# A change to a kernel

A Trainium2 kernel in Tile. Each change is traced through the code before it is run; then its result is given, and at the end why.

## The inputs

From the reference program:

~~~python
D_MODEL = 1024
BATCH = 1
SEQ = 256
DEPTH = 2
N_HEADS = 16
HEAD_DIM = 64
N_KV_HEADS = 4
ROT_DIM = HEAD_DIM // 4
ROPE_THETA = 500000.0
MOBA_BLOCK = 256
MOBA_TOPK = 3
MOBA_QCHUNK = 32
WINDOW = 128
D_FF = 2816
CONV_W = 3
N_A = DEPTH // 2
N_B = DEPTH - N_A
EPS = 1e-6
NEG = -1e30
DEPTH_2 = 1
CHUNK = 64
A_HEADS = 8
A_DK = 128
A_DV = 256
CONV_W_2 = 4
B_HEADS = 4
B_DK = 256
B_DV = 512
ROPE_BASE = 10000.0
D_FF_2 = 4 * D_MODEL
A_QK = A_HEADS * A_DK
A_V = A_HEADS * A_DV
B_QK = B_HEADS * B_DK
B_V = B_HEADS * B_DV
IN_SIZES = (A_QK, A_QK, A_V, A_V, A_HEADS, A_HEADS, B_QK, B_QK, B_V, B_V, D_MODEL, D_MODEL)
D_IN = sum(IN_SIZES)
_drawn_inputs = setup_inputs
def setup_inputs(seed=0):
    out = dict(first_inputs(seed))
    for name, value in second_inputs(seed + 1).items():
        if name != "x":
            out[name + "_2"] = value
    return out
def setup_inputs(seed=0):
    import zlib
    import numpy as np
    out = dict(_drawn_inputs(seed))
    spreads = {}
    factors = {'attn_norm': 8.0, 'kv_norm': 8.0, 'sinks_b': 46.691, 'ffn_norm': 2.977, 'conv_b': 5.948}
    for name, (base, spread) in spreads.items():
        noise = np.random.default_rng([zlib.crc32(name.encode()), seed]).standard_normal(out[name].shape)
        drawn = base * np.exp(spread * noise) if base else spread * noise
        out[name] = __import__('jax').numpy.asarray(drawn.astype(out[name].dtype))
    for name, factor in factors.items():
        out[name] = (out[name] * factor).astype(out[name].dtype)
    return out
~~~

## The kernel

This version passes the check below. Parts that the changes do not touch are left out, as marked.

~~~python
from contextlib import ExitStack
import numpy as np
import concourse.bass as bass
import concourse.tile as tile
from concourse import mybir
from concourse._compat import with_exitstack
F32 = mybir.dt.float32
F32R = mybir.dt.float32r
BF = mybir.dt.bfloat16
I32 = mybir.dt.int32
U8 = mybir.dt.uint8
AF = mybir.ActivationFunctionType
OP = mybir.AluOpType
def pause(n):
    for _ in range(n):
        yield
T = 256
D = 1024
EPS = 1e-6
LEVELS = 5
LA = 3
HB = 6
RAW = 4
N_RN = (0, 1, 1, 5)
N_SY = (0, 6, 4, 4, 3)
N_STAT = (0, 3, 5, 2, 5)
N_AD0 = (4, 0, 0, 0, 0, 0, 0, 2)
N_AD1 = (3, 2, 1, 3, 0, 0, 2, 0)
N_CONV4 = (0, 1, 2, 2)
N_M1 = (1, 1, 2, 3)
MAGIC = 12582912.0
GAP_X, GAP_W = 112, 112
SWAP = list(range(8, 16)) + list(range(8)) + list(range(16, 32))
QB_HEADS = [(p, 4 + p) for p in range(4)] + [(8 + p, 12 + p) for p in range(4)]
PRM = [("g_attn0", 8), ("g_attn1", 8), ("g_kv", 8), ("g_ffn0", 8), ("g_ffn1", 8), ("g_fin", 8),
       ("g_mixpre", 8), ("g_mixpost", 8), ("g_mlppre", 8),
       ("cw0", 132), ("cw1", 132), ("cb0", 44), ("cb1", 44), ("conv_a", 128),
       ("norm_a", 2), ("norm_b", 16), ("a_log", 8), ("dt_bias", 8), ("sinks", 16),
       ("invf", 1), ("sgn", 1)]
CST = [("ident", 128), ("le", 128), ("gt", 128), ("decw", 4 * 256), ("cosb", 256), ("sinb", 256)]
def offsets(spec):
    out, o = {}, 0
    for n, w in spec:
        out[n] = (o, o + w)
        o += w
    return out, o
PRM_O, PRM_N = offsets(PRM)
CST_O, CST_N = offsets(CST)
PRM_A = PRM_O["cw0"][0]
CST_A = CST_O["decw"][0]
@with_exitstack
def body(ctx: ExitStack, tc: tile.TileContext, a):
    nc = tc.nc
    V, S, PE, G = nc.vector, nc.scalar, nc.tensor, nc.gpsimd
    ctx.enter_context(tc.manual_schedule())
    one = ctx.enter_context(tc.tile_pool(name="one", bufs=1))
    wk = ctx.enter_context(tc.tile_pool(name="wk", bufs=2))
    ps = ctx.enter_context(tc.tile_pool(name="ps", bufs=1, space=bass.MemoryType.PSUM))
    def T1(shape, dt=F32, name=None):
        return one.tile(shape, dt, name=name)
    def TW(shape, tag, bufs=2, dt=F32):
        return wk.tile(shape, dt, name=tag, tag=tag, bufs=bufs)
    side = {"n": 0, "dbusy": False}
    taken = {"w": [], "s": [], "d": []}
    BANKS = {"w": 2, "s": 2, "d": 4}
    def PT(tag="side"):
        if tag == "side":
            age = {t: taken[t][-BANKS[t]] if len(taken[t]) >= BANKS[t] else 0 for t in "sd"}
            tag = "s" if side["dbusy"] or deferred or age["s"] <= age["d"] else "d"
        side["n"] += 1
        taken[tag].append(side["n"])
        return ps.tile([128, 512], F32, name="ps_" + tag, tag=tag, bufs=BANKS[tag])
    xT = T1([128, 8, T], name="xT")
    T1([128, GAP_X], name="gap")
    TW([128, GAP_W], "gap", 1)
    XH, XL = T1([128, 8, T], F32R, "XH"), T1([128, 8, T], F32R, "XL")
    OH, OL = T1([128, 16, T], F32R, "OH"), T1([128, 16, T], F32R, "OL")
    REG = T1([128, 4096], name="REG")
    prm, cst = T1([128, PRM_N], name="prm"), T1([128, CST_N], name="cst")
    lvl = T1([128, LEVELS, 32], U8, "lvl")
    def P_(n, i=None):
        lo, hi = PRM_O[n]
        return prm[:, lo:hi] if i is None else prm[:, lo + i:lo + i + 1]
    def C_(n):
        lo, hi = CST_O[n]
        return cst[:, lo:hi]
    nc.scalar.dma_start(prm[:, :PRM_A], a["prm"][:, :PRM_A])
    def load_x(b):
        nc.sync.dma_start(xT[:, 2 * b:2 * b + 2], a["x"][:, 2 * b:2 * b + 2])
    load_x(0)
    ident = C_("ident")
    ones = T1([128, 1], name="ones")
    V.memset(ones, 1.0)
    warm = T1([128, 1], name="warm")
    S.copy(warm, ones)
    mhalf = T1([128, 16], name="mhalf")
    V.memset(mhalf, -0.5)
    half = T1([128, 2], name="half")
    V.memset(half, 0.5)
    EPS2 = T1([128, 2], name="EPS2")
    V.memset(EPS2, EPS)
    def bc(ap, n):
        return ap[:, None, :].to_broadcast([ap.shape[0], n, ap.shape[1]])
    def v2(t):
        return t.rearrange("p (a b) -> p a b", a=2)
    def mm(out, lhsT, rhs, start, stop):
        PE.matmul(out, lhsT, rhs, start=start, stop=stop, skip_group_check=True)
    def cp(eng, out, in_, scale=None):
        if eng == "S":
            S.activation(out, in_, AF.Copy, scale=scale) if scale is not None else S.copy(out, in_)
        elif scale is None:
            V.tensor_copy(out, in_)
        else:
            V.tensor_scalar(out, in_, scale, None, op0=OP.mult)
    def tr(out, in_):
        PE.transpose(out, in_, ident)
    chunks, pieces, halves = [], [], []
    raws = {}
    parts = {}
    state = {"dma": 0, "hi": 0, "lo": 0, "part": 0}
    where, last_of = {}, []
    deferred = []
    class Chunk:
        def __init__(self, src, cols, npieces, mm, pre=None, post=None):
            self.src, self.cols, self.np, self.mm = src, cols, npieces, mm
            self.pre, self.post = pre, post or {}
            self.bank = None
            self.g = min(2, npieces)
    def add(ck):
        ck.i = len(chunks)
        chunks.append(ck)
        return ck
    def order():
        for ck in chunks:
            pieces.extend((ck, s) for s in range(ck.np))
            halves.extend((ck, s) for s in range(0, ck.np, ck.g))
        where.update({(ck.i, s + j): n for n, (ck, s) in enumerate(halves) for j in range(ck.g)})
        last_of.extend([0] * len(halves))
        for i, (ck, s) in enumerate(pieces):
            last_of[where[ck.i, s]] = i
    def emit_dma(n):
        ck, s = halves[n]
        w = ck.cols // ck.np * ck.g
        raws[n] = TW([128, 1024], "raw", RAW)
        c = s * ck.cols // ck.np
        nc.sync.dma_start(raws[n][:, :w], ck.src[:, c:c + w])
    def emit_hi(n):
        ck, s = halves[n]
        w = ck.cols // ck.np * ck.g
        hi = TW([128, 1024], "hi", LA + 1, F32R)
        S.activation(hi[:, :w], raws[n][:, :w], AF.Copy)
        parts[n] = [hi, w]
    def emit_lo(n, c):
        hi, w = parts[n][:2]
        if c == 0:
            parts[n].append(TW([128, 1024], "lo", LA + 1, F32R))
        lo = parts[n][2]
        c = slice(c, min(c + 512, w))
        V.tensor_tensor(lo[:, c], raws[n][:, c], hi[:, c].bitcast(F32), op=OP.subtract)
        if c.stop < w:
            return c.stop
        raws.pop(n)
        parts[n] = (hi, lo)
        return 0
    def load_w():
        emit_dma(state["dma"])
        state["dma"] += 1
    def ahead(i):
        while state["dma"] < len(halves) and state["dma"] < state["lo"] + RAW:
            load_w()
        done = False
        if state["lo"] < state["hi"]:
            state["part"] = emit_lo(state["lo"], state["part"])
            done = True
            if state["part"]:
                return True
            state["lo"] += 1
        if state["hi"] < len(halves) and (state["hi"] < LA + 1 or last_of[state["hi"] - LA - 1] < i):
            emit_hi(state["hi"])
            state["hi"] += 1
            done = True
        return done
    def weights(i, ck, s):
        n = where[ck.i, s]
        while state["lo"] < n or state["lo"] == n and state["part"] <= s % ck.g * 512:
            assert ahead(i - 1)
        hi, lo = parts[n][0], parts[n][-1]
        w = ck.cols // ck.np
        c = slice(s % ck.g * w, s % ck.g * w + w)
        if last_of[n] == i:
            del parts[n]
        return hi[:, c], lo[:, c]
    active, running, used = [], [], {}
    def start(gen):
        active.append(gen)
        return gen
    def step(gen):
        running.append(gen)
        try:
            next(gen)
        except StopIteration:
            active.remove(gen)
        running.pop()
    def others():
        for g in list(active):
            if g in active and g not in running:
                step(g)
    def drain(gen):
        while gen in active:
            step(gen)
    RING = {"y": 2, "qk": 3, "qn": 2, "v": 4, "zg": 4, "DD": 2, "nLT": 2, "AT": 2, "z": 1}
    def hold(shape, tag):
        while used.get(tag, 0) >= RING[tag]:
            others()
        used[tag] = used.get(tag, 0) + 1
        if tag == "z":
            return REG[:, 3072:4096].rearrange("p (h t c) -> p h t c", h=2, t=2)
        return TW(shape, tag, RING[tag])
    def free(*tags):
        for t in tags:
            used[t] -= 1
    def wbank(more=0):
        if len(deferred) + more >= 6:
            drain(cur["stat"])
            late()
        return PT("w" if len(deferred) + more < 2 else "d")
    def waiting():
        return cur["stat"] in active or cur.get("kv") in active
    def late(n=99):
        while deferred and n:
            deferred.pop(0)()
            n -= 1
    def wpost(post):
        def f(bank):
            if waiting():
                deferred.append(lambda: post(bank))
            else:
                late()
                post(bank)
        return f
    def drain_all():
        while active:
            others()
    def products(todo, xl_last=False):
        for j in (0, 2, 1) if xl_last else (0, 1, 2):
            for o, a0, a1, b0, b1, first, last in todo:
                mm(o, *((a0, b0), (a0, b1), (a1, b0))[j], first and j == 0, last and j == 2)
    def W_chunk(src, xs, post, pre=None, bank=None):
        def m(ck, s, hi, lo):
            xh, xl = xs
            if s == 0:
                ck.bank = PT(bank) if bank else wbank()
            todo = []
            for kk in range(2):
                k = 2 * s + kk
                for f in range(2):
                    c = slice(kk * 256 + f * 128, kk * 256 + f * 128 + 128)
                    todo.append((ck.bank[:, f * T:(f + 1) * T], hi[:, c], lo[:, c], xh[:, k], xl[:, k], k == 0 and f == 0, k == 7))
            products(todo, s == 0 and 0)
        return add(Chunk(src, 2048, 4, m, pre, {3: lambda ck: wpost(post)(ck.bank)}))
    def X_chunk(src, xs, post, pre=None):
        def m(ck, s, hi, lo):
            xh, xl = xs
            if s == 0:
                ck.bank = wbank()
            todo = []
            for kk in range(2):
                k = 2 * s + kk
                for t in range(2):
                    c = slice(kk * T, kk * T + T)
                    tt = slice(t * 128, t * 128 + 128)
                    todo.append((ck.bank[:, t * T:(t + 1) * T], xh[:, k, tt], xl[:, k, tt], hi[:, c], lo[:, c], k == 0 and t == 0, k == 7))
            products(todo, True)
        return add(Chunk(src, 2048, 4, m, pre, {3: lambda ck: wpost(post)(ck.bank)}))
    def N_chunk(src, xs, n, post):
        def m(ck, s, hi, lo):
            xh, xl = xs
            ck.bank = PT("d")
            o = ck.bank[:n, :T]
            for k in range(8):
                c = slice(k * n, k * n + n)
                mm(o, hi[:, c], xh[:, k], k == 0, False)
                mm(o, hi[:, c], xl[:, k], False, False)
                mm(o, lo[:, c], xh[:, k], False, k == 7)
        return add(Chunk(src, 8 * n, 1, m, None, {0: lambda ck: wpost(post)(ck.bank)}))
    class DGroup:
        pass
    def D_chunk(grp, src, c, n, ops, post=None, pre=None, done=None):
        def m(ck, s, hi, lo):
            if c == 0:
                if s == 0:
                    if deferred:
                        drain(cur["stat"])
                        late()
                    grp.banks = [None] * 4
                    side["dbusy"] = True
                grp.banks[s] = PT("d")
            todo = []
            for kk in range(2):
                for f in range(2):
                    w = slice(kk * 256 + f * 128, kk * 256 + f * 128 + 128)
                    todo.append((grp.banks[s][:, f * T:(f + 1) * T], hi[:, w], lo[:, w], *ops(2 * c + kk),
                                 c == 0 and kk == 0 and f == 0, c == n - 1 and kk == 1))
            products(todo)
        p = {}
        def dpost(s):
            if s == 3:
                side["dbusy"] = False
            post(s, grp.banks[s])
        if c == n - 1:
            for s in range(4):
                p[s] = (lambda s: lambda ck: dpost(s))(s)
        elif done is not None:
            p[3] = lambda ck: done(c)
        return add(Chunk(src, 2048, 4, m, pre, p))
    def D_tail(grp, src, n, ops, post, pre=None):
        for j in range(2):
            def m(ck, s, hi, lo, j=j):
                bank = grp.banks[2 * j + s // 2]
                todo = []
                for kk in range(2):
                    for f in range(2):
                        w = slice(kk * 256 + f * 128, kk * 256 + f * 128 + 128)
                        todo.append((bank[:, f * T:(f + 1) * T], hi[:, w], lo[:, w],
                                     *ops(2 * (n - 2) + 2 * (s % 2) + kk), False, s % 2 == 1 and kk == 1))
                products(todo)
            def dpost(b):
                if b == 3:
                    side["dbusy"] = False
                post(b, grp.banks[b])
            add(Chunk(src[j], 2048, 4, m, pre if j == 0 else None,
                      {1: lambda ck, j=j: dpost(2 * j), 3: lambda ck, j=j: dpost(2 * j + 1)}))
    def W_pair(src, xs, posts):
        xh, xl = xs
        banks = []
        def mk(j):
            def m(ck, s, hi, lo):
                k = 4 * j + s
                if k == 0:
                    banks.extend([wbank(), wbank(1)])
                todo = []
                for g in range(2):
                    for f in range(2):
                        c = slice(g * 256 + f * 128, g * 256 + f * 128 + 128)
                        todo.append((banks[g][:, f * T:(f + 1) * T], hi[:, c], lo[:, c], xh[:, k], xl[:, k],
                                     k == 0 and f == 0, k == 7))
                products(todo, k == 0)
            return m
        def done(ck):
            for g in range(2):
                wpost(posts[g])(banks[g])
        add(Chunk(src[0], 2048, 4, mk(0)))
        add(Chunk(src[1], 2048, 4, mk(1), None, {3: done}))
    def X_pair(src, xs, posts):
        xh, xl = xs
        banks = []
        def mk(j):
            def m(ck, s, hi, lo):
                k = 4 * j + s
                if k == 0:
                    banks.extend([wbank(), wbank(1)])
                todo = []
                for t in range(2):
                    tt = slice(t * 128, t * 128 + 128)
                    todo.append((banks[t], xh[:, k, tt], xl[:, k, tt], hi, lo, k == 0, k == 7))
                products(todo, True)
            return m
        def done(ck):
            for t in range(2):
                wpost(posts[t])(banks[t])
        add(Chunk(src[0], 2048, 4, mk(0)))
        add(Chunk(src[1], 2048, 4, mk(1), None, {3: done}))
    def slots(t):
        return OH[:, t % 16], OL[:, t % 16]
    def split_gain(k, g, hi, lo):
        S.activation(hi, xT[:, k], AF.Copy, scale=g)
        V.scalar_tensor_tensor(lo, xT[:, k], g, hi.bitcast(F32), op0=OP.mult, op1=OP.subtract)
    def split(src, hi, lo):
        S.activation(hi, src, AF.Copy)
        yield
        V.tensor_tensor(lo, src, hi.bitcast(F32), op=OP.subtract)
    class Norm:
        def __init__(self, tag="nacc"):
            self.acc, self.tag = None, tag
        def room(self, b):
            if b == 0:
                self.acc = TW([128, 512], self.tag, RING.get(self.tag, 1))
                return self.acc
            return TW([128, 512], "sq")
        def feed(self, b, sq):
            if b in (1, 2):
                V.tensor_tensor(self.acc, self.acc, sq, op=OP.add)
            if b == 2:
                V.tensor_tensor(self.acc[:, :T], self.acc[:, :T], self.acc[:, T:], op=OP.add)
            self.sq = sq
        def sums(self, out):
            sum_ch(out, [self.acc[:, :T], self.sq[:, :T], self.sq[:, T:]])
    def sum_ch(out, parts):
        for t in range(2):
            for j in range(0, 128, 32):
                for i, x in enumerate(parts):
                    c = t * 128 + j
                    mm(out[j:j + 32, t:t + 1], x[:, c:c + 32], ones, i == 0, i == len(parts) - 1)
    def square(src, sq=None):
        if sq is None:
            sq = TW([128, 512], "sq")
        S.activation(sq, src, AF.Square)
        return sq
    def rows(tok, n, bank):
        for t in range(n):
            tr(bank[:, t * 128:t * 128 + 128], tok[:, t:t + 1].to_broadcast([128, 128]))
    RB = T1([128, T], name="RB")
    RTOK = T1([128, 2], name="RTOK")
    def renorm():
        xn = {}
        def lo(k):
            V.tensor_tensor(XL[:, k:k + 2], xn[k], XH[:, k:k + 2].bitcast(F32), op=OP.subtract)
            free("qn")
        for k in range(0, 8, 2):
            yield from pause(N_RN[k // 2])
            xn[k] = hold([128, 2, T], "qn")
            V.tensor_tensor(xn[k], TG[:, k:k + 2], bc(RB, 2), op=OP.mult)
            S.activation(XH[:, k:k + 2], xn[k], AF.Copy)
            if k:
                lo(k - 2)
        lo(6)
    def stat(norm):
        ni[0] += 1
        n = ni[0]
        yield from pause(N_SY[n])
        p = PT("s")
        norm.sums(p)
        m = TW([128, 2], "tok2", 4)
        V.tensor_scalar(m, p[:, :2], 1.0 / D, EPS, op0=OP.mult, op1=OP.add)
        G.tensor_tensor(RTOK, m, mhalf[:, :2], op=OP.pow)
        yield from pause(N_STAT[n])
        p = PT("s")
        rows(RTOK, 2, p)
        S.copy(RB, p[:, :T])
    cur = {}
    ni = [0]
    CT, ST = T1([128, T], name="CT"), T1([128, T], name="ST")
    CR, SR = T1([128, T], name="CR"), T1([128, T], name="SR")
    def angles():
        posi, kq, pf, ang = SR.bitcast(I32), CR, CT, ST
        yield from pause(4)
        c1 = 6.28125
        c2 = float(np.float32(np.round((2 * np.pi - c1) * 2 ** 20) / 2 ** 20))
        c3 = float(np.float32(2 * np.pi - c1 - c2))
        pi = float(np.float32(3.1415925))
        V.tensor_copy(pf, posi)
        V.tensor_scalar(ang, pf, P_("invf"), None, op0=OP.mult)
        yield from pause(4)
        V.tensor_scalar(kq, ang, float(np.float32(0.15915494309189535)), MAGIC, op0=OP.mult, op1=OP.add)
        V.tensor_scalar(kq, kq, MAGIC, None, op0=OP.subtract)
        yield from pause(4)
        for c in (c1, c2, c3):
            V.scalar_tensor_tensor(ang, kq, -c, ang, op0=OP.mult, op1=OP.add)
        V.tensor_scalar(ang, ang, -pi, pi, op0=OP.max, op1=OP.min)
        V.scalar_tensor_tensor(pf, ang, -1.0, ang, op0=OP.mult, op1=OP.max)
        V.tensor_scalar(pf, pf, -1.0, float(np.float32(np.pi / 2)), op0=OP.mult, op1=OP.add)
        yield from pause(3)
        S.activation(CT, pf, AF.Sin)
        S.activation(ST, ang, AF.Sin)
        yield from pause(3)
        V.tensor_scalar(ST, ST, P_("sgn"), None, op0=OP.mult)
        masks2()
    def rope_rows():
        V.tensor_tensor(CR, CT, RB, op=OP.mult)
        V.tensor_tensor(SR, ST, RB, op=OP.mult)
    def rope(bank, out, C, S_):
        sw, t1 = TW([128, 512], "u"), TW([128, 512], "y")
        V.stream_shuffle(sw, bank, mask=SWAP)
        V.tensor_tensor(v2(t1), v2(bank), bc(C, 2), op=OP.mult)
        V.tensor_tensor(v2(sw), v2(sw), bc(S_, 2), op=OP.mult)
        V.tensor_tensor(out, v2(t1), v2(sw), op=OP.add)
    MF, MW = T1([128, 256], BF, "MF"), T1([128, 256], BF, "MW")
    identb = T1([128, 128], BF, "identb")
    maskB = MW[:, 0:128]
    def masks2():
        t = TW([128, T], "e")
        V.tensor_tensor(t[:, :128], C_("le"), ident, op=OP.subtract)
        V.memset(MF[:, :128], 0.0)
        for m in (MF, MW):
            V.tensor_scalar(m[:, 128:], t[:, :128], -1e30, None, op0=OP.mult)
        V.tensor_tensor(t[:, 128:], C_("gt"), ident, op=OP.add)
        V.tensor_scalar(maskB, t[:, 128:], -1e30, None, op0=OP.mult)
        V.tensor_copy(identb, ident)
        for o in BLOCKS:
            V.tensor_copy(ident32[o], ident[o, o])
        for t in FULL:
            G.memset(t[0], 0.0)
            G.memset(t[1], 0.0)
    def attend(q, k, v, slot, window=False, sink=None, delay=0, done=False):
        yield from pause(delay + 1)
        mx = TW([128, 4], "mx", 4)
        nm = TW([128, 4], "nm", 4)
        sums = TW([128, 4], "sums", 4)
        e = [TW([128, 384], "h", HB) for _ in range(2)]
        qbs = ((0, slice(0, 128), MW[:, 128:256]), (1, slice(128, 384), MW if window else MF))
        for h in range(2):
            r = slice(64 * h, 64 * h + 64)
            b = PT()
            mm(b[:, 0:128], q[r, 0:128], k[r, 0:128], True, False)
            mm(b[:, 128:384], q[r, 128:256], k[r, 0:256], True, False)
            for qb, c, m in qbs:
                i = 2 * h + qb
                V.tensor_tensor_reduce(e[h][:, c], b[:, c], m, 0.125, -3e38 if sink is None else P_("sinks", sink + h),
                                       op0=OP.add, op1=OP.max, accum_out=mx[:, i:i + 1])
        if done:
            free("qk")
        V.tensor_scalar(nm, mx, -1.0, None, op0=OP.mult)
        for h in range(2):
            for qb, c, _ in qbs:
                i = 2 * h + qb
                S.activation(e[h][:, c], e[h][:, c], AF.Exp, bias=nm[:, i:i + 1], accum_out=sums[:, i:i + 1])
        if sink is not None:
            es = TW([128, 4], "es", 4)
            for h in range(2):
                S.activation(es[:, 2 * h:2 * h + 2], nm[:, 2 * h:2 * h + 2], AF.Exp,
                             bias=P_("sinks", sink + h))
        yield from pause(2)
        if sink is not None:
            V.tensor_tensor(sums, sums, es, op=OP.add)
        ri = TW([128, 4], "ri", 4)
        V.reciprocal(ri, sums)
        for h in range(2):
            for qb, c in ((0, slice(0, 128)), (1, slice(128, 384))):
                i = 2 * h + qb
                cp("V", e[h][:, c], e[h][:, c], ri[:, i:i + 1])
        yield from pause(1)
        pT = [TW([128, 384], "h", HB) for _ in range(2)]
        for h in range(2):
            b = PT()
            for i in range(3):
                tr(b[:, i * 128:i * 128 + 128], e[h][:, i * 128:i * 128 + 128])
            cp("S", pT[h], b[:, :384])
        yield from pause(1)
        b = PT()
        for h in range(2):
            o = slice(64 * h, 64 * h + 64)
            mm(b[o, 0:256], v(0, h), pT[h][:, 0:256], True, False)
            mm(b[o, 128:256], v(1, h), pT[h][:, 256:384], False, True)
        o = TW([128, T], "e")
        cp("S", o, b[:, :T])
        yield from split(o, *slots(slot))
    VA = REG[:, 0:2048].rearrange("p (t c) -> p t c", t=2)
    xs0 = (XH, XL)
    xsR = (OH[:, 8:16], OL[:, 8:16])
    TG = REG[:, 2048:4096].rearrange("p (k t) -> p k t", k=8)
    fed = {}
    def feed_x(b, g, xs, norm, norm2=None, g2=None, first=False):
        s = slice(2 * b, 2 * b + 2)
        for k in (2 * b, 2 * b + 1):
            cp("V" if first else "V", TG[:, k], xT[:, k], g[:, k:k + 1])
        S.activation(xs[0][:, s], TG[:, s], AF.Copy)
        if not first:
            sq = square(xT[:, s], norm.room(b))
        if norm2:
            sq2 = norm2.room(b)
            for i in range(2):
                S.activation(sq2[:, i * T:i * T + T], xT[:, 2 * b + i], AF.Square, scale=g2[:, 2 * b + i:2 * b + i + 1])
        if first:
            yield
        else:
            yield from pause(3)
        V.tensor_tensor(xs[1][:, s], TG[:, s], xs[0][:, s].bitcast(F32), op=OP.subtract)
        if first:
            yield
            sq = square(xT[:, s], norm.room(b))
        norm.feed(b, sq)
        if norm2:
            norm2.feed(b, sq2)
    def feed(b, *p, **kw):
        fed[b] = start(feed_x(b, *p, **kw))
        step(fed[b])
    def start_stat(norm):
        cur["stat"] = start(stat(norm))
    n0 = Norm()
    def v0_pair(t):
        return lambda bank: cp("S", VA[:, t, 0:512], bank, RTOK[:, t:t + 1])
    def v0_post(c):
        def f(bank):
            for t in range(2):
                S.activation(VA[:, t, c * 256:c * 256 + 256], bank[:, t * T:t * T + T], AF.Copy,
                             scale=RTOK[:, t:t + 1])
        return f
    att = {}
    def qk0_post(j):
        def f(bank):
            if j == 0:
                drain(cur["ang"])
                rope_rows()
            qk = hold([128, 2, T], "qk")
            rope(bank, qk, CR, SR)
            att[j] = start(attend(qk[:, 0], qk[:, 1],
                                  lambda t, h: VA[:, t, j * 128 + h * 64:j * 128 + h * 64 + 64],
                                  j, delay=N_AD0[j], done=True))
        return f
    X_pair(a["wv0p"], xsR, [v0_pair(t) for t in range(2)])
    for c in range(2, 4):
        X_chunk(a["wv0"][c - 2], xsR, v0_post(c))
    for j in range(8):
        W_chunk(a["wqk0"][j], xsR, qk0_post(j))
    def resid(norm, s, bank, gain):
        V.tensor_tensor(xT[:, 2 * s:2 * s + 2], xT[:, 2 * s:2 * s + 2], v2(bank), op=OP.add)
        feed(s, P_(gain), xsR, norm)
        if s == 3:
            start_stat(norm)
    def o_post(norm, gain):
        return lambda s, bank: resid(norm, s, bank, gain)
    def need(*js):
        def f():
            for j in js:
                while j not in att:
                    others()
                drain(att[j])
        return f
    g0 = DGroup()
    nf0 = Norm()
    for c in range(2):
        D_chunk(g0, a["wo0"][c], c, 4, slots, None, need(2 * c, 2 * c + 1))
    D_tail(g0, a["wo0t"], 4, slots, o_post(nf0, "g_ffn0"), need(4, 5, 6, 7))
    def evac(u, bank, raw):
        if raw:
            V.tensor_tensor(u, v2(bank), bc(RB, 2), op=OP.mult)
        else:
            cp("S", u, v2(bank))
    def tables():
        lvli = REG[:, 0:LEVELS * 32].bitcast(I32)
        nc.scalar.dma_start(lvli, a["lvl"])
        nc.scalar.dma_start(cst[:, CST_A:], a["cst"][:, CST_A:])
        def cast():
            yield from pause(40)
            V.tensor_copy(lvl.rearrange("p a b -> p (a b)"), lvli)
        start(cast())
    def ffn(l, dpost):
        cw, cb = "cw%d" % l, "cb%d" % l
        tasks = {}
        def act(j, bank):
            u = TW([128, 2, T], "u")
            y = hold([128, 2, T], "y")
            evac(u, bank, True)
            for i in range(2):
                t = j + 22 * i
                S.activation(y[:, i], u[:, i], AF.Identity, bias=P_(cb, t), scale=P_(cw, 3 * t + 2))
            yield from pause(2)
            for s in (1, 2):
                for i in range(2):
                    V.scalar_tensor_tensor(y[:, i, s:], u[:, i, :T - s], P_(cw, 3 * (j + 22 * i) + 2 - s),
                                           y[:, i, s:], op0=OP.mult, op1=OP.add)
            sg = TW([128, T], "e")
            S.activation(sg, y[:, 0], AF.Silu)
            yield from pause(2)
            V.tensor_tensor(sg, sg, y[:, 1], op=OP.mult)
            free("y")
            yield from split(sg, *slots(j % 8))
        def post(j):
            def f(bank):
                tasks[j] = start(act(j, bank))
                step(tasks[j])
            return f
        def pre(c):
            def f():
                drain(tasks[2 * c])
                drain(tasks[2 * c + 1])
            return f
        grp = DGroup()
        def dchunk(c):
            D_chunk(grp, a["wd%d" % l][c], c, 11, lambda t: slots(t % 8), None, pre(c))
        W_pair(a["wu%dp" % l], xsR, [post(0), post(1)])
        if l == 0:
            chunks[-2].pre = tables
        for j in range(2, 22):
            W_chunk(a["wu%d" % l][j - 2], xsR, post(j))
            if j % 2 == 1 and j >= 5:
                dchunk((j - 5) // 2)
        def last():
            pre(9)()
            pre(10)()
        D_tail(grp, a["wd%dt" % l], 11, lambda t: slots(t % 8), dpost, last)
    n1 = Norm()
    def ffn0_post(s, bank):
        def second():
            yield from ()
            for k in range(8):
                split_gain(k, P_("g_kv", k), XH[:, k], XL[:, k])
        resid(n1, s, bank, "g_attn1")
        if s == 3:
            cur["kv"] = start(second())
    ffn(0, ffn0_post)
    KB, VB = [REG[:, 2048 + 512 * i:2560 + 512 * i].rearrange("p (a t) -> p a t", a=2) for i in range(2)]
    def k1_post(bank):
        rope(bank, KB, CR, SR)
    def v1_post(bank):
        for t in range(2):
            cp("V", VB[:, t], bank[:, t * T:t * T + T], RTOK[:, t:t + 1])
    def q1_task(c, bank):
        q = hold([128, 2, T], "qk")
        rope(bank, q, CR, SR)
        while not kready:
            yield
        for i in range(2):
            p = 2 * c + i
            kt = p // 4
            att[p] = start(attend(q[:, i], KB[:, kt],
                                  (lambda kt: lambda t, h: VB[:, t, (2 * kt + h) * 64:(2 * kt + h) * 64 + 64])(kt),
                                  p, True, 2 * p, N_AD1[p], i == 1))
    kready = []
    def q1_post(c):
        def f(bank):
            if c == 0:
                rope_rows()
            step(start(q1_task(c, bank)))
        return f
    def kv1_post(bank):
        k1_post(bank)
        kready.append(1)
    W_pair(a["wq1p"], xsR, [q1_post(c) for c in range(2)])
    W_chunk(a["wk1"][0], xs0, kv1_post)
    X_chunk(a["wv1"][0], xs0, v1_post)
    for c in range(2, 4):
# ... lines 723 to 728 left out
    GF = T1([128, 8], name="GF")
# ... lines 730 to 750 left out
    def resid2(s, bank):
        if s == 0:
            V.tensor_tensor(GF, P_("g_fin"), P_("g_mixpre"), op=OP.mult)
        V.tensor_tensor(xT[:, 2 * s:2 * s + 2], xT[:, 2 * s:2 * s + 2], v2(bank), op=OP.add)
        feed(s, GF, xsR, na, nb, P_("g_fin"))
        if s == 3:
            cur["stat"] = start(stat2())
    ffn(1, resid2)
    DEC = REG[:, 0:8 * 384].rearrange("p (h c) -> p h c", h=8)
    BETA, NBETA = T1([128, 2, 8], name="BETA"), T1([128, 2, 8], name="NBETA")
    GG = T1([128, 2, 8], name="GG")
    x1done = {}
    def x1_task():
        for k in range(8):
            yield from pause(12)
            V.scalar_tensor_tensor(xT[:, k], xT[:, k], P_("g_fin", k), RB1, op0=OP.mult, op1=OP.mult)
# ... lines 767 to 803 left out
        def spread(h):
            gx = TW([128, 2, 128], "e")
            for t in range(2):
                V.tensor_scalar(gx[:, t], C_("le"), GG[:, t, h:h + 1], None, op0=OP.mult)
            return gx
# ... lines 809 to 824 left out
    def bda_post(bank):
        cur["dec"] = start(decay_task(bank))
    def conv4(src, u, y, base):
        for i in range(2):
            cp("S", y[:, i], src[:, i], P_("conv_a", 4 * base[i] + 3))
        for s in range(1, 4):
            yield from pause(N_CONV4[s])
            for i in range(2):
                V.scalar_tensor_tensor(y[:, i, s:], u[:, i, :T - s], P_("conv_a", 4 * base[i] + 3 - s),
                                       y[:, i, s:], op0=OP.mult, op1=OP.add)
    vt, sz, delta, knorm = {}, {}, {}, {}
    def conv_silu(bank, base, out, raw):
        u = TW([128, 2, T], "u")
        y = hold([128, 2, T], "y")
        evac(u, bank, raw)
        yield from conv4(u if raw else v2(bank), u, y, base)
        yield from pause(2)
        while "dec" not in cur or cur["dec"] in active:
            yield
        S.activation(out, y, AF.Silu)
        free("y")
    def v_task(h, bank):
        va = hold([128, 2, T], "qk")
        yield from conv_silu(bank, (16 + 2 * h, 17 + 2 * h), va, h == 0)
        yield from pause(2)
        while h not in knorm:
            yield
        p = PT()
# ... lines 853 to 860 left out
    BLOCKS = [slice(o, o + 32) for o in range(0, 128, 32)]
    FULL = [(T1([128, 4, 128], name="DT%d" % i), T1([64, 4, 64], name="DF%d" % i)) for i in range(2)]
# ... lines 863 to 866 left out
    def delta_task(h, bank):
# ... lines 868 to 871 left out
        if i == 0:
            P = pairs[h // 2] = Pair()
# ... lines 874 to 878 left out
        P = pairs[h // 2]
# ... lines 880 to 883 left out
        for x, out, b in ((k, P.nLT[:, i], nbk), (q, P.AT[:, i], bk)):
            p = PT()
            mm(p[:, 0:256], k[:, 0:128], x, True, True)
            mm(p[:, 256:384], k[:, 128:256], x[:, 128:256], True, True)
            if x is k:
                dg = TW([128, 256], "e").rearrange("p (t c) -> p t c", t=2)
                for t in range(2):
# ... lines 891 to 899 left out
            V.scalar_tensor_tensor(out[:, 256:384], p[:, 256:384], b[:, 1:2], DEC[:, h, 256:384],
                                   op0=OP.mult, op1=OP.mult)
            if x is k:
                for o in BLOCKS:
                    V.copy_predicated(P.DD[o, 1, 2 * i:2 * i + 2], bc(lvl[o, 0], 2), nd[o, :, o])
# ... lines 905 to 909 left out
    def pair_task(n, P):
# ... lines 911 to 917 left out
        def nd(g):
            return nLT[:, g // 2, 256 * (g % 2):256 * (g % 2) + 128]
        for s in range(1, 7):
# ... lines 921 to 924 left out
            X = TW([128, 4, 64], "X")
# ... lines 926 to 964 left out
            else:
                for g in range(4):
                    mm(pv[0:64, g], X[64:128, g], DT[64:128, g, 64:128], True, True)
                V.tensor_copy(DT[0:64, :, 64:128], pv[0:64])
        while any(h not in vt for h in heads):
            yield
        v = [vt.pop(h) for h in heads]
        z = hold([128, 2, 2, 256], "z")
        yield
# ... lines 974 to 989 left out
        free("v", "v", "DD", "nLT")
        while any(h not in sz for h in heads):
            yield
        zg, sqs = [sz.pop(h) for h in heads], []
        for i in range(2):
            yield
# ... lines 996 to 1018 left out
        for i in range(2):
            V.tensor_tensor(zg[i], zg[i], bc(p[:, i * T:i * T + T], 2), op=OP.mult)
        for i, h in enumerate(heads):
            yield
            yield from split(zg[i], OH[:, 2 * h:2 * h + 2], OL[:, 2 * h:2 * h + 2])
            free("zg")
    def z_post(h):
        def f(bank):
            drain(cur["dec"])
            z = hold([128, 2, T], "zg")
            S.activation(z, v2(bank), AF.Silu)
            sz[h] = z
        return f
    def qka_post(h):
        def f(bank):
            delta[h] = start(delta_task(h, bank))
            step(delta[h])
        return f
    def va_post(h):
        def f(bank):
            step(start(v_task(h, bank)))
        return f
    vbt = {}
    def vb0_post(t):
        def f(bank):
            for c in range(2):
                if t == 0:
                    vbt[0, c] = hold([128, 2, 256], "v")
                cp("S", vbt[0, c][:, t], bank[:, c * 256:c * 256 + 256], RTM[:, t:t + 1])
        return f
# ... lines 1049 to 1062 left out
    GA = REG[:, 0:2048].rearrange("p (k t) -> p k t", k=8)
    GB = REG[:, 2048:4096].rearrange("p (k t) -> p k t", k=8)
    def gate_post(dst, c, pre=None):
        def f(bank):
            if pre:
                pre()
            S.activation(dst[:, 2 * c:2 * c + 2], v2(bank), AF.Sigmoid)
        return f
    szb, ret, qkr = {}, {}, {}
    dadone = [0]
    def rotary(bank, out):
        A, B = TW([128, 2, T], "u"), TW([128, 2, T], "y")
        V.tensor_tensor(A, v2(bank), bc(C_("cosb"), 2), op=OP.mult)
        V.tensor_tensor(B, v2(bank), bc(C_("sinb"), 2), op=OP.mult)
        V.tensor_tensor(out[:, 0], A[:, 0], B[:, 1], op=OP.subtract)
        V.tensor_tensor(out[:, 1], A[:, 1], B[:, 0], op=OP.add)
    def ret_task(h):
        q, k = qkr.pop((h, 0)), qkr.pop((h, 1))
        yield from pause(4)
        p = PT()
# ... lines 1083 to 1086 left out
        free("qn", "qn")
        sT = TW([128, 384], "h", HB)
        dw = C_("decw")[:, h * T:h * T + T]
        V.tensor_tensor(sT[:, :T], p[:, :T], dw, op=OP.mult)
        V.tensor_tensor(sT[:, T:], p[:, T:384], dw[:, :128], op=OP.mult)
        while h not in szb or len(szb[h]) < 2 or (h, 1) not in vbt:
            yield
        sqs = []
# ... lines 1095 to 1127 left out
    def qkb_post(h, i):
        def f(bank):
            o = hold([128, 2, T], "qn")
            rotary(bank, o)
            qkr[h, i] = o
            if h == 3 and i == 0:
                cur["x1"] = start(x1_task())
            if i == 1:
                ret[h] = start(ret_task(h))
        return f
    def vb_post(h, c):
        def f(bank):
            v = hold([128, 2, 256], "v")
            for t in range(2):
                cp("V", v[:, t], bank[:, t * T:t * T + T])
            vbt[h, c] = v
        return f
    def gb_post(h, c):
        def f(bank):
            z = hold([128, 2, T], "zg")
            S.activation(z, v2(bank), AF.Silu)
            szb.setdefault(h, []).append(z)
        return f
    def da_post(s, bank):
        V.tensor_tensor(GA[:, 2 * s:2 * s + 2], GA[:, 2 * s:2 * s + 2], v2(bank), op=OP.mult)
        dadone[0] = 8
    def da_done(c):
        dadone[0] = c + 1
    ga_ = DGroup()
    da = [0]
    def da_chunk():
        c = da[0]
        da[0] += 1
        def pre():
            for h in (range(8) if c == 0 else (c,)):
                drain(delta[h])
        D_chunk(ga_, a["wbra"][c], c, 8, slots, da_post, pre, da_done)
    for h in range(4):
        for i in range(2):
            W_chunk(a["wqkb"][2 * h + i], xs0, qkb_post(h, i))
        if h > 0 and da[0] < 8:
            da_chunk()
        for c in range(2 if h else 0):
            X_chunk(a["wvb"][2 * h + c - 2], xs0, vb_post(h, c))
        if h > 0 and da[0] < 8:
            da_chunk()
        for c in range(2):
            W_chunk(a["wgb"][2 * h + c], xs0, gb_post(h, c))
        if h > 0 and da[0] < 8:
            da_chunk()
        if h == 0:
# ... lines 1179 to 1184 left out
    def db_post(s, bank):
        t = TW([128, 2, T], "y")
        V.tensor_tensor(t, GB[:, 2 * s:2 * s + 2], v2(bank), op=OP.mult)
        V.tensor_tensor(t, t, GA[:, 2 * s:2 * s + 2], op=OP.add)
        mixes[s] = start(split(t, XH[:, 2 * s:2 * s + 2], XL[:, 2 * s:2 * s + 2]))
        step(mixes[s])
# ... lines 1191 to 1193 left out
    def xslots(t):
        return XH[:, t], XL[:, t]
    YG = REG[:, 0:2048].rearrange("p (k t) -> p k t", k=8)
# ... lines 1197 to 1200 left out
    def mix_post(s, bank):
        sq = square(bank, nmix.room(s))
        for i in range(2):
            cp("S", YG[:, 2 * s + i], bank[:, i * T:i * T + T], P_("g_mixpost", 2 * s + i))
        nmix.feed(s, sq)
        ygg[s] = hold([128, 2, 256], "v")
        for i in range(2):
            cp("V", ygg[s][:, i], YG[:, 2 * s + i], P_("g_mlppre", 2 * s + i))
        if s == 3:
            mix_fin()
    def x1g_task():
        for k in range(8):
            yield
            cp("S", X1G[:, k], xT[:, k], P_("g_mlppre", k))
    xtok, ytok = {}, {}
    def to_tok(src, s, banks):
        for t in range(2):
            for i in range(2):
                c = (2 * s + i) % 4 * 128
                tr(banks[t][:, c:c + 128], src[:, 2 * s + i, t * 128:t * 128 + 128])
    def x_tok(h):
        banks = [PT("s") for _ in range(2)]
        to_tok(xT, 2 * h, banks)
        to_tok(xT, 2 * h + 1, banks)
        for t in range(2):
            xtok[t, h] = hold([128, 2, T], "zg").rearrange("p a b -> p (a b)")
            cp("S", xtok[t, h], banks[t])
    def y_tok(h):
        banks = [PT("d") for _ in range(2)]
        to_tok(YG, 2 * h, banks)
        to_tok(YG, 2 * h + 1, banks)
        for t in range(2):
            ytok[t, h] = banks[t]
    def mix_fin():
        drain(cur["x1g"])
        side["dbusy"] = True
        y_tok(0)
        p = PT("s")
# ... lines 1239 to 1245 left out
        R = p[:, :T]
        def lo(k, n):
            y = ygg[k // 2][:, k % 2:k % 2 + n]
            V.tensor_tensor(XL[:, k:k + n], y, XH[:, k:k + n].bitcast(F32), op=OP.subtract)
            if (k + n) % 2 == 0:
                free("v")
# ... lines 1252 to 1262 left out
    GR = REG[:, 2048:3072]
    YO = REG[:, 0:2048].rearrange("p (t c) -> p t c", t=2)
    def res_task():
# ... lines 1266 to 1268 left out
        for h in range(2):
            for t in range(2):
                V.scalar_tensor_tensor(xtok[t, h], ytok[t, h], RM[:, t:t + 1], xtok[t, h], op0=OP.mult, op1=OP.add)
                S.activation(TW([128, 512], "sq"), xtok[t, h], AF.Square, accum_out=sums[:, h, t:t + 1])
        side["dbusy"] = False
        yield from pause(3)
        V.tensor_tensor(E1, sums[:, 0], sums[:, 1], op=OP.add)
# ... lines 1276 to 1278 left out
    def wout_pre(c):
        def f():
            drain(mixes[c])
            if c == 0:
                drain(cur["x1"])
                cur["x1g"] = start(x1g_task())
            x_tok(c)
        return f
# ... lines 1287 to 1290 left out
    def m_act(j, bank):
        t = TW([128, 2, T], "y")
        S.activation(t, v2(bank), AF.Relu)
        yield
        S.activation(t, t, AF.Square)
        s = slice((2 * j) % 16, (2 * j) % 16 + 2)
        yield from split(t, OH[:, s], OL[:, s])
    def m_post(j):
        def f(bank):
            mtask[j] = start(m_act(j, bank))
            step(mtask[j])
        return f
# ... lines 1303 to 1305 left out
    def y_mm(k, h, ts, hi, lo):
        xh, xl = slots(k)
        todo = []
        for t in ts:
            tt = slice(t * 128, t * 128 + 128)
            todo.append((yb[t, h], xh[:, tt], xl[:, tt], hi, lo, k == 0, k == 31))
        products(todo, True)
    def y_post(t, h):
# ... lines 1314 to 1320 left out
        if h:
            for g in range(2):
                c = slice(512 * g, 512 * g + 512)
                n = 2 if t and g else 1
                for j in range(n):
                    cc = slice(c.start + j * 512 // n, c.start + (j + 1) * 512 // n)
# ... lines 1327 to 1329 left out
    def m_down(c):
        def m(ck, s, hi, lo):
            k, h = 2 * c + s // 2, s % 2
            if k == 0:
                side["dbusy"] = True
                for t in range(2):
                    yb[t, h] = PT("d")
            if c < 14:
                y_mm(k, h, (0, 1), hi, lo)
                return
            y_mm(k, h, (0,), hi, lo)
            tail.append((k, h, hi, lo))
        def post(ck):
            drain(cur["res"])
            for h in range(2):
                y_post(0, h)
            for h in range(2):
                for k, g, hi, lo in tail:
                    if g == h:
                        y_mm(k, h, (1,), hi, lo)
                y_post(1, h)
# ... lines 1351 to 1368 left out
    def more(n):
        for _ in range(n):
            ahead(-1)
# ... lines 1372 to 1382 left out
    nc.sync.dma_start(prm[:, PRM_A:], a["prm"][:, PRM_A:])
    for i, (ck, s) in enumerate(pieces):
        if s == 0 and ck.pre:
            ck.pre()
        hi, lo = weights(i, ck, s)
        ck.mm(ck, s, hi, lo)
        others()
        if s in ck.post:
            ck.post[s](ck)
        if deferred and not waiting():
            late()
        ahead(i)
# ... lines 1395 to 1397 left out
def pack(inp):
    f = np.float32
    def A(n):
        return np.asarray(inp[n])
    def wc(w, cols):
        return w[:, cols].reshape(8, 128, len(cols)).transpose(1, 0, 2).reshape(128, -1)
    def wset(w, collist):
        return np.ascontiguousarray(np.stack([wc(w, c) for c in collist]))
    def dset(w):
        n = w.shape[0] // 256
        return np.ascontiguousarray(
            w.reshape(n, 2, 128, 4, 256).transpose(0, 2, 3, 1, 4).reshape(n, 128, 2048))
    def pair(w, cols):
        return np.ascontiguousarray(w[:, cols].reshape(2, 4, 128, 512).transpose(0, 2, 1, 3).reshape(2, 128, 2048))
    def wsetp(name, w, collist):
        out[name + "p"] = pair(w, np.concatenate(collist[:2]))
        out[name] = wset(w, collist[2:])
    def dsett(name, w):
        out[name] = dset(w[:-512])
        out[name + "t"] = np.ascontiguousarray(
            w[-512:].reshape(4, 128, 2, 2, 256).transpose(2, 1, 3, 0, 4).reshape(2, 128, 2048))
# ... lines 1419 to 1464 left out
    def vec(v):
        return v.reshape(-1, 128).T
    def row(v):
        return np.broadcast_to(v[None], (128, v.shape[0]))
# ... lines 1469 to 1494 left out
    J, I = r(256)[:, None], r(256)[None, :]
# ... lines 1496 to 1514 left out
def build(nc, arrays):
    a = {k: nc.dram_tensor("in_" + k, v.shape, mybir.dt.from_np(v.dtype), kind="ExternalInput").ap()
         for k, v in arrays.items()}
    a["out"] = nc.dram_tensor("out_x", (2, 128, D), F32, kind="ExternalOutput").ap()
    with tile.TileContext(nc) as tc:
        body(tc, a)
def kernel(**inputs):
    import concourse.bacc as bacc
    from concourse.bass_utils import run_bass_kernel_spmd
    arrays = pack(inputs)
    nc = bacc.Bacc("TRN2", target_bir_lowering=False, num_devices=1, dynamic_dma_scratch_size=1024)
    build(nc, arrays)
    r = run_bass_kernel_spmd(nc, [{"in_" + k: v for k, v in arrays.items()}], core_ids=[0])
    y = r.results[0]["out_x"]
    return y.reshape(1, T, D)
~~~

## The check

Each version is built for the chip and then run in the instruction-level simulator with its race detector on. The run must end, and the outputs must be finite and agree with the reference within bounds. A version can fail by a data race, a semaphore race, a deadlock, NaN or inf, wrong values, a read of memory that it has not written, or a refusal by the build. The simulator fills memory that was never written with NaN and refuses most reads of bytes that still belong to an earlier tile. Tile gives a tile its slot at its first write; tiles of one tag take their slots in the order in which the code first writes them, while other ready work may be reordered; a deadlock over slots is found when the kernel is built.

## Change 1, to the kernel above

~~~diff
--- before.py
+++ after.py
@@ -19,13 +19,13 @@
 EPS = 1e-6
 LEVELS = 5
 LA = 3
-HB = 6
+HB = 8
 RAW = 4
 N_RN = (0, 1, 1, 5)
 N_SY = (0, 6, 4, 4, 3)
-N_STAT = (0, 3, 5, 2, 5)
+N_STAT = (0, 3, 8, 2, 5)
 N_AD0 = (4, 0, 0, 0, 0, 0, 0, 2)
-N_AD1 = (3, 2, 1, 3, 0, 0, 2, 0)
+N_AD1 = (1, 2, 3, 4, 0, 2, 0, 2)
 N_CONV4 = (0, 1, 2, 2)
 N_M1 = (1, 1, 2, 3)
 MAGIC = 12582912.0
@@ -223,10 +223,15 @@
         if len(deferred) + more >= 6:
             drain(cur["stat"])
             late()
+        if hot and not deferred:
+            hot.pop()
+            return PT("d")
         return PT("w" if len(deferred) + more < 2 else "d")
+    hot = []
     def waiting():
         return cur["stat"] in active or cur.get("kv") in active
     def late(n=99):
+        hot[:] = [0, 0] if len(deferred) > 1 and not side["dbusy"] else []
         while deferred and n:
             deferred.pop(0)()
             n -= 1
@@ -397,8 +402,8 @@
             sum_ch(out, [self.acc[:, :T], self.sq[:, :T], self.sq[:, T:]])
     def sum_ch(out, parts):
         for t in range(2):
-            for j in range(0, 128, 32):
-                for i, x in enumerate(parts):
+            for i, x in enumerate(parts):
+                for j in range(0, 128, 32):
                     c = t * 128 + j
                     mm(out[j:j + 32, t:t + 1], x[:, c:c + 32], ones, i == 0, i == len(parts) - 1)
     def square(src, sq=None):
@@ -519,7 +524,7 @@
             for h in range(2):
                 S.activation(es[:, 2 * h:2 * h + 2], nm[:, 2 * h:2 * h + 2], AF.Exp,
                              bias=P_("sinks", sink + h))
-        yield from pause(2)
+        yield from pause(2 if sink is None else 3)
         if sink is not None:
             V.tensor_tensor(sums, sums, es, op=OP.add)
         ri = TW([128, 4], "ri", 4)
~~~

### Trace

1. The diff, hunk by hunk.
 - `HB` 6 to 8: tag "h" in pool wk, tiles [128, 384] F32, used in `attend` (e, pT) and in `ret_task` (sT).
 - `N_STAT[2]` 5 to 8, and `N_AD1`: counts of generator yields before the RTOK broadcast in `stat` and before the layer-1 `attend` bodies.
 - `wbank` and `late`: a list `hot`; up to two W/X-chunk banks after a multi-entry `late` come from tag "d" (4 banks) rather than "w" (2 banks).
 - `sum_ch`: loops over parts and 32-column groups swapped; PSUM [128, 2] region of one bank, start/stop flags.
 - `attend`: one more yield when `sink` is given.

2. HB space. One "h" tile is 384 × 4 = 1536 bytes per partition, so two more cost 3072 bytes. The large printed tiles: xT 8192, XH and XL 16384, OH and OL 32768, REG 16384, which make 73728. prm columns: 9×8 = 72, cw 264, cb 88, conv_a 128, then 2+16+8+8+16+1+1 = 52, total 604, or 2416 bytes. cst: 384 + 1024 + 512 = 1920 columns, 7680 bytes. raw, hi and lo have 4 bufs of 4096 bytes each, 49152. Running sum 132976. Rings: qk 3×2048, qn 2×2048, v 4×2048, zg 4×2048, y 2×2048, u 2×2048, sq 2×2048, nacc 2048, h 8×1536 = 12288, e 2×1024 add 51200 or so, giving about 184 KB in decimal bytes. CT, ST, CR, SR, RB add 5120; FULL adds 2×(2048+1024) = 6144; DD, nLT, AT and X add more. Their shapes sit partly in omitted lines, as do other tiles, so the total cannot be formed. The Trainium skill's SBUF page gives about 208 KiB usable, 212992 bytes, and the kernel also requests a smaller DMA scratch (`dynamic_dma_scratch_size=1024`). The printed sum leaves room around 15 to 20 KB before unseen tiles; 3 KiB cannot be shown to overflow.

3. HB lifetimes. Each `attend` takes two "h" for e and two for pT. With more buffers each tile is reused later than before, so slot waiting only loosens. No deadlock grows from this.

4. Moved `sum_ch` loops. Output for group j, token half t is `out[j:j+32, t:t+1]`, lhsT `x[:, c:c+32]`, K=128, M=32, N=1. Start is `i == 0`. Old order: for t=0, j=0: i=0,1,2; then j=32 and so on. New order: t=0, i=0: j=0,32,64,96; i=1: the same four; i=2: the same four; then t=1.
 The question is whether a start in quadrant j clears bits of another quadrant's open group. The PSUM page of the Trainium skill states the zero region as the bank times the 32-partition quadrants the matmul writes; M=32 from partition j is exactly one quadrant. For t=0, i=0, j=32 clears quadrant 1 only; quadrant 0's bit for column 0 stays set, and i=1, j=0 adds. Groups in different quadrants of one bank are independent by that page.
 Then t=1, i=0, j=0 starts in quadrant 0 and clears column 0's bit as well, but column 0 has already taken i=2, since t remains the outer loop. The data stay. Had t been inner, the sum would have been lost; here it is not.

5. Column tiles concurrently writing one bank: different column tiles may access the same bank, disjoint partitions; the warning concerns different row tiles, and all these matmuls have K=128 from partition 0. The instruction set is unchanged, only its order. `skip_group_check=True` is set in `mm`, so interleaved groups are not refused by that check.

6. `hot` as a name. `hot = []` stands after `wbank` and before `late`, both closures in `body`; neither runs before the assignment, as chunk `m` functions run in the final loop. `hot[:] =` mutates, so no local shadowing occurs in `late`.

7. When `hot` fills. `late()` runs with `len(deferred) > 1` and `dbusy` False: two credits. A call with 0 or 1 deferred clears it. `wpost`'s f calls `late()` with deferred empty once nothing waits, which sets `[]`. So at W_chunk completion the remaining credit dies.
 First trip, ffn: `W_pair` and W_chunks 2.. run while stat is active; their posts append. With deferred at 4 say, the main loop's `if deferred and not waiting(): late()` sets hot to two and flushes. Next chunk at s == 0: hot nonempty, deferred empty, takes "d". At its last piece, `ck.post` calls `late()`, empty, hot cleared. Hence usually one chunk per flush uses a "d" bank; a W_pair may use two.

8. Could that "d" bank collide with a D group's four? `D_chunk` at c==0 takes four PT("d") over s=0..3. If a W_chunk's "d" bank preceded, one of the D group's four banks may take its slot, and then waits for its readers. The W bank's readers are in its post, emitted at s==3 of that chunk, or within a generator step directly afterwards (`act` does `evac` before its first yield; `attend` reads its own banks). `q1_task`, whose step performs `rope` first, reads the bank immediately. `v_task` and `conv_silu`: `evac` first, but `conv4(u if raw else v2(bank), …)` reads the bank in its first `cp` before any pause, since `hold` may run others but not the D chunk's m. The read is thus emitted before any later chunk piece.

9. Can credits survive until dbusy is True? `late` in `D_chunk` at s==0 runs under `if deferred:` with dbusy not yet True, so credits may become two there. Then dbusy becomes True and four D banks follow. Afterwards a W_chunk inside the open group at `wbank` finds hot with two credits, deferred empty, and calls PT("d"): a fifth "d" tile while four D banks are still accumulating until the tail.
 For this the first D chunk of ffn (j==5, `dchunk(0)`) must start with two or more deferred. Sequence: pair 0,1 then j=2,3,4,5, then D. Posts deferred: 0, 1, 2, 3, 4, 5 as long as stat stays active. At j=4 `wbank` sees 4; at j=5 it sees 5. If stat still runs at D, six deferred flush there.

10. How long does stat last? After `start_stat` in layer 0's last resid, stat n=1: `pause(6)`, sums, `N_STAT[1]=3`, rows: about 10 steps. `others()` runs once per piece, plus inside `hold`. W_pair is 8 pieces; the 8th post is at piece 8, so both banks defer; the end falls in chunk j=2 around step 10. So before D, deferred is 0 and hot is [0,0], used at j=3, cleared by its post.
 For n=3 (ffn 1): `N_SY[3]=4`, `N_STAT[3]=2`: 7 or so steps, shorter than the pair. For n=2 with 8: 4+8 gives about 13 steps, in layer 1's q/kv chunks; layer 1's first D chunk starts many chunks later, drained by `need`. `kv` task finishes in one step.

11. Attention D groups and mixer. `g0` comes with stat n0 long done. Mixer: `stat2` is omitted, its length unknown; `ga_` starts after a whole head h=1, and posts before it call `late()` empty, which clears hot. A W_chunk post with nothing waiting always precedes D. For the ffn D chunk at j=5, posts of j=3..5 clear it.

12. Other claims on "d": `N_chunk` and `PT("side")` with dbusy False take short-lived banks. A W "d" bank opened before side tiles cycle: an open W bank spans 4 pieces; if `attend` takes four more "d" via `age`, a fourth later "d" first write can wait for the W bank's reader, emitted after, only if the other three "d" slots are still held. In layer 1 after the flush, `PT` picks "d" only when `age["d"] < age["s"]`, so it alternates by oldest: d's oldest becomes the fresh W tile only after three more d's, and then its number is compared with s's, s having two banks. Choosing "d" then needs `taken["s"][-2]` newer than the W number: s takes two after W, then d's oldest is W while s's oldest is newer, so d would be chosen while the W bank is open. That needs 2 s and 3 d side tiles within 4 pieces.

13. Flush in layer 1: q posts 0, 1 and kv perhaps are deferred at piece 8 to 12, then the flush starts q1_tasks. Each attend starts with `pause(N_AD1+1)`: 1→2, 2→3, 3→4, 4→5, with `kready` after kv. The hot chunk is `wv1` or the next wq; within its 4 pieces p=0 takes two banks and p=1 two, p=2 two at staggered steps: up to six side tiles by piece 4 of the hot chunk is conceivable. However stat ends near step 13, in or at the end of the wk1 chunk; if the flush is after piece 13, the hot bank is the next chunk whose s==0 comes at piece 17, by which time the side tiles cycle in the same code order. A W bank would have to be overtaken between its s==0 and s==3 with five side banks; p0 takes 2 at step 3, p1 2 at step 4, and p2 later, unlike five in between before the post, though the exact count is not fully fixed by the printed lines.

14. Forecast: the interleaved `sum_ch` is closed by the quadrant rule; the `hot` credits are cleared by the empty `late()` in `wpost` before any D group opens. The riskiest access is the W bank in tag "d", closed by that clearing and by the short span between opening and post. A pass is the likelier outcome, with a slot deadlock the remaining risk.

Verdict before the run: it passes the check (chance of passing: 73 in 100).

### Result

The version passed the check. It also gave the right result on a Trainium2 chip.

## Why change 1 passed

A near version deadlocked:

~~~text
DeadlockException: Deadlock detected!
Tile h_4602 (needed by I-4608, InstTensorCopy from kernel.py::110) is waiting for a slot of tag 'h' (without tag= or offset=, a tile's tag is its name) of pool 'wk' (bufs=6); all of that tag's slots are held by h_4483, h_4484, h_4521, h_4522, h_4567, h_4568.
Tile raw_4829 (needed by I-4830, InstDMACopy from kernel.py::146) is waiting for a slot of tag 'raw' (without tag= or offset=, a tile's tag is its name) of pool 'wk' (bufs=4); all of that tag's slots are held by raw_4463, raw_4541, raw_4628, raw_4738.
If the tiles on a line above must be live at the same time, raise bufs= for their tag or give some of them another tag.
[cut]
~~~

From that version to this one:

~~~diff
--- before.py
+++ after.py
@@ -20,5 +20,5 @@
 LEVELS = 5
 LA = 3
-HB = 6
+HB = 8
 RAW = 4
 N_RN = (0, 1, 1, 5)
~~~

The place that could break is the "h" ring. Each `attend` holds two `e` tiles from its `tensor_tensor_reduce` until the `tr` calls have read them; its two `pT` tiles take their slots at the copies that follow each half's `tr` calls. This change makes `N_AD1` start (1, 2, 3, 4) and gives sink heads `pause(3)` instead of `pause(2)`, so each layer-1 `e` pair is held one step longer and the staggering differs. `HB = 8` gives those overlapping tiles two more slots.

The near version differs only in `HB = 6`. There six tiles in three consecutive-id pairs hold every slot, and h_4602 waits for one. Its first write is an `InstTensorCopy` from `cp`; the "h" tile written by an unscaled copy is `pT`, so this is likely a `pT` tile, and likely in layer 1. The blocked raw_4829 is listed beside it. The message is cut, so which reader of the six could not proceed is not shown. The deciding rule comes from the message: all of the tag's slots are held, and tiles that must be live at the same time need a larger bufs or another tag. The earlier kernel passed with six slots; the near version, with six slots and every other hunk of change 1, deadlocked. The runs do not separate the new delays and pause from the `hot` and `sum_ch` hunks.

The trace in hindsight. The forecast was right, but no step tested why `HB` rose. Step 3 correctly says more slots only loosen waiting, yet never counts the tiles needed under the new `N_AD1` and `pause(3)`.

Step 2 is false: "51200 or so"; its listed rings add to 55296 bytes, so the room left is about 13 KB and not "15 to 20 KB".

Step 10 is false: "stat n=1" for layer 0's last resid. `n0` must have taken n=1, as `v0_pair` reads `RTOK`, so `nf0` is n=2 and the 8 in `N_STAT` lengthens ffn 0's stat, about 13 steps. So "n=3 (ffn 1)" and n=2 "in layer 1's q/kv chunks" are misplaced too: n=3 is `n1`, the stat of layer 1's attention.

Step 10's "used at j=3" is also false, and with it step 7's "usually one chunk per flush". When the main loop flushes before a chunk's last piece, that chunk's own post calls `late()` with `deferred` empty and clears `hot` before the next `wbank`.

Step 13 is false: "stat ends near step 13" in layer 1; that stat is n=3, 4 plus 2 pauses, done by its 7th step.

The pass settles step 13's slot doubt. Step 4's quadrant rule holds. Step 11 rested on left-out `stat2`, and its "after a whole head h=1" is false: the first `da_chunk` follows only the two `wqkb` chunks of h=1.

To carry over. When generator delays or pauses that stagger tasks sharing a pool tag change together with that tag's bufs, count the tiles of the tag live at once under the new timing, not only whether more slots fit.
